# A change to a kernel

A Trainium2 kernel in raw Bass. Each change is traced through the code before it is run; then its result is given, and at the end why.

## The inputs

From the reference program:

~~~python
D_MODEL = 2048
BATCH = 1
SEQ = 256
DEPTH = 2
MIX_WIDTH = D_MODEL
A_HEAD_DIM = 64
A_WIDTH = 3 * D_MODEL // 8
A_Q_HEADS = A_WIDTH // A_HEAD_DIM
A_KV_HEADS = A_Q_HEADS // 3
A_GROUP = A_Q_HEADS // A_KV_HEADS
A_KV_WIDTH = A_KV_HEADS * A_HEAD_DIM
WINDOW = 128
ATTN_BLOCK = 128
ROPE_THETA = 500000.0
ROT_DIM = A_HEAD_DIM // 4
B_WIDTH = D_MODEL // 4
B_CONV_WIDTH = 31
C_HEAD_DIM = 128
C_HEADS = (MIX_WIDTH - A_WIDTH - B_WIDTH) // C_HEAD_DIM
C_WIDTH = C_HEADS * C_HEAD_DIM
C_CONV_WIDTH = 4
CHUNK = 64
EPS = 1e-6
MAX_POS_OFFSET = 4096
COL_SPLITS = (A_WIDTH, A_KV_WIDTH, A_KV_WIDTH, A_WIDTH,
              2 * B_WIDTH, B_WIDTH,
              3 * C_WIDTH, C_HEADS, C_HEADS, C_WIDTH)
IN_COLS = sum(COL_SPLITS)
EXPAND = 2
D_INNER = EXPAND * D_MODEL
PLE_DIM = 256
N_MIXERS = 2
POOL_WINDOWS = (2, 4, 8, 16)
N_POOL_GROUPS = len(POOL_WINDOWS)
POOL_GROUP_DIM = D_INNER // N_POOL_GROUPS
LRU_HEADS = 16
LRU_BLOCK = D_INNER // LRU_HEADS
CONV_WIDTH = 4
def setup_inputs(seed=0):
    out = dict(first_inputs(seed))
    for name, value in second_inputs(seed + 1).items():
        if name != "x":
            out[name + "_2"] = value
    return out
def setup_inputs(seed=0):
    import zlib
    import numpy as np
    out = dict(_drawn_inputs(seed))
    spreads = {}
    factors = {'norm_w': 2.894,
     'q_norm_w': 8.0,
     'k_norm_w': 8.0,
     'sinks': 18.051,
     'b_conv_b': 5.075,
     'b_ln_w': 8.0,
     'b_ln_b': 8.0,
     'b_pw_b': 6.482,
     'c_onorm_w': 5.056,
     'conv_b_2': 26.952,
     'lru_ba_2': 194.001,
     'lru_bx_2': 64.0,
     'g_ple_in_2': 32.84,
     'g_pre_2': 6.934,
     'g_post_2': 8.0,
     'pool_b_2': 8.0,
     'pool_scale_2': 8.0,
     'lru_wa_2': 4.732,
     'g_ple_out_2': 8.0}
    for name, (base, spread) in spreads.items():
        noise = np.random.default_rng([zlib.crc32(name.encode()), seed]).standard_normal(out[name].shape)
        drawn = base * np.exp(spread * noise) if base else spread * noise
        out[name] = __import__('jax').numpy.asarray(drawn.astype(out[name].dtype))
    for name, factor in factors.items():
        out[name] = (out[name] * factor).astype(out[name].dtype)
    return out
~~~

## The kernel

This version passes the check below. Parts that the changes do not touch are left out, as marked.

~~~python
import numpy as np
import concourse.bass as bass
from concourse import mybir
from contextlib import ExitStack
F32 = mybir.dt.float32
F32R = mybir.dt.float32r
I32 = mybir.dt.int32
ALU = mybir.AluOpType
ACT = mybir.ActivationFunctionType
AX = mybir.AxisListType
T = 256
NRAW = 3
NSPL = 3
SPLIT = ("w_in", "w_out", "w_in_2", "w_out_2", "w_ple_gate_2", "pool_w_2")
SLOT = 2048
LNEXP = "natural_log_exp_and_others"
def plan():
    ch = []
    def cols(name, l, c0, n, nkt=16, step=4):
# ... lines 20 to 35 left out
        for part, gs in ((late, (0, 1)), (soon, (0, 1)), (late + soon, (2,)), (late + soon, (3,))):
# ... lines 37 to 114 left out
def column_table():
    at, n = {}, 0
    for name, v in const_columns().items():
        at[name] = n
        n += v.shape[1]
    for name in CHAN:
        at[name] = n
        n += int(np.prod(SHAPE[name])) // 128
    for name in ROW:
        at[name] = n
        n += int(np.prod(SHAPE[name]))
# ... lines 126 to 160 stand in the diff
    ctx = ExitStack()
    with ctx:
        TB = ctx.enter_context(nc.sbuf_tensor("TB", [128, NT], F32))
        SM = ctx.enter_context(nc.sbuf_tensor("SM", [128, 800], F32))
        POSI = ctx.enter_context(nc.sbuf_tensor("POSI", [128, 8], I32))
        W = ctx.enter_context(nc.sbuf_tensor("W", [128, NRAW, SLOT], F32))
# ... lines 167 to 171 left out
        Q = ctx.enter_context(nc.sbuf_tensor("Q", [128, NQ], F32))
        q_at = NQ_BASE(nc, NQ)
        def over(name, off, shape, dt=F32):
            return nc.alloc_sbuf_tensor_at(name, shape, dt, offset=q_at + 4 * off)
        X = over("X", 10240, [128, 2, 2048])
# ... lines 177 to 181 left out
        DL = over("DL", 16384, [128, 8, 256], F32R)
        E = over("E", 14336, [128, 2, 2048])
# ... lines 184 to 197 stand in the diff
            return TB[:, AT[name]:AT[name] + n]
        def row(name, l):
# ... lines 200 to 226 stand in the diff
            i = side_at[0] % 4
            side_at[0] += 1
            return i, side_free[i]
        def sbank(i):
            return PS[:, 2048 + 512 * i:2560 + 512 * i]
        main_free = [None, None]
# ... lines 233 to 243 stand in the diff
        used = [0]
# ... lines 245 to 276 stand in the diff
                self.i = main_at[0] % 2
                main_at[0] += 1
                self.bank = [PS[:, 1024 * self.i + 512 * b:1024 * self.i + 512 * b + 512] for b in range(2)]
                self.free = main_free[self.i]
                self.src, self.src_toks, self.ncols, self.mode, self.nk, self.done = src, src_toks, ncols, mode, nk, 0
            def feed(self, kts=None, col=0, last_use=True, stride=None):
                c = used[0]
                name, l, k0, nk, c0, n = chunks[c]
                shape = lambda v: v.rearrange("p (k n) -> p k n", k=nk)
                if name in SPLIT:
# ... lines 287 to 293 stand in the diff
                    x = self.src(kt)
                    passes = ((lo, x[0]), (hi, x[1]), (hi, x[0])) if name in SPLIT else ((raw, x),)
                    for n_p, (w, s) in enumerate(passes):
                        first = self.done == 0 and n_p == 0
                        last = self.done == self.nk - 1 and n_p == len(passes) - 1
                        end = kl == nk - 1 and n_p == len(passes) - 1
                        if self.mode == "cm":
# ... lines 301 to 319 stand in the diff
                if last_use:
                    use(c, t)
                pump()
            def all(self):
                while self.done < self.nk:
# ... lines 325 to 333 left out
        def proj(ncols, mode="cm", nk=16):
            return Group(from_h, ht, ncols, mode, nk).all()
        x_tok = [xt] * 4
# ... lines 337 to 339 left out
        def sumsq(g, tok, scratch):
            for t in range(2):
                r = act(scratch, X[:, t, 512 * g:512 * g + 512], ACT.Square, tok, sq_war[0],
                        accum_out=SM[:, 4 * t + g:4 * t + g + 1])
            sq_war[0] = None
            return r
        def rstd_of(ssum, n, o, tok, eps="eps"):
            lnexp()
# ... lines 348 to 354 stand in the diff
            xtk = {}
            for g in range(4):
                for t in range(2):
                    xtk[g] = ts(xv[:, t, 512 * g:512 * g + 512], X[:, t, 512 * g:512 * g + 512], SM[:, 10 + t:11 + t],
                                None, ALU.mult, None, r, x_tok[g], xn_war)
            off = AT[gname] + 16 * l
            for k in range(0, 16, 2):
# ... lines 362 to 367 left out
                for j in range(2):
                    g_ap = TB[:, off + k + j:off + k + j + 1]
                    src = sbank(i)[:, 256 * j:256 * j + 256]
# ... lines 371 to 376 left out
        ROPE = SM[:, 64:64 + 32]
        sin_t = ROPE[:, 0:16].rearrange("p (t c) -> p t c", t=2)
        cos_t = ROPE[:, 16:32].rearrange("p (t c) -> p t c", t=2)
        def rope_tables():
# ... lines 381 to 387 stand in the diff
            C3 = float(np.float32(2 * np.pi - 6.28125 - float(np.float32(2 * np.pi - 6.28125))))
            MAGIC = 12582912.0
            lim = 3.1415925
            for shift, add, dst in ((0.0, 0.0, ROPE[:, 0:16]), (0.25, float(np.float32(np.pi / 2)), ROPE[:, 16:32])):
                b = ts(kk, ang, float(1 / (2 * np.pi)), shift, ALU.mult, ALU.add, b)
                b = ts(kk, kk, MAGIC, None, ALU.add, None, b)
# ... lines 394 to 396 left out
                b = stt(dst, kk, -C3, dst, ALU.mult, ALU.add, b)
                b = ts(dst, dst, add, lim, ALU.add, ALU.min, b)
                b = ts(dst, dst, -lim, None, ALU.max, None, b)
            return act(ROPE, ROPE, ACT.Sin, b)
        def softplus(o, x, s, n, tok):
            e_, z, q = s[:, 0:n], s[:, n:2 * n], s[:, 2 * n:3 * n]
# ... lines 403 to 409 stand in the diff
            for k in (15, 13, 11, 9, 7, 5, 3):
                a = stt(e_, e_, 1.0 / k, q, ALU.add, ALU.mult, a)
            a = stt(e_, e_, 1.0, z, ALU.add, ALU.mult, a)
            a = ts(e_, e_, 2.0, None, ALU.mult, None, a)
            return stt(o, x, 0.0, e_, ALU.max, ALU.add, a)
        RAW = sc(0, 18 * 259).rearrange("p (i c) -> p i c", i=18)
        CT = sc(4662, 4608).rearrange("p (i c) -> p i c", i=18)
        CQ, CK, CV = sc(4662, 1536), sc(4662 + 1536, 1536), sc(4662 + 3072, 1536)
        o0 = 4662 + 4608
        KB, EG, DS, DI, KD = (sc(o0, 1536), sc(o0 + 1536, 1536), sc(o0 + 3072, 1536), sc(o0 + 4608, 1536),
                              sc(o0 + 6144, 1536))
        SS, VN = CK, KB[:, 0:768]
        UU, TT_, XX = sc(0, 1536), sc(1536, 1536), sc(3072, 1536)
# ... lines 423 to 425 left out
        gs = SM[:, 128:512]
        c_free = [None]
        def delta_net(l, silu_tok, ba_tok, ba_bank_free):
# ... lines 429 to 441 left out
            g_t = tt(gg, gg, ea.unsqueeze(2).to_broadcast([128, 6, 2]), ALU.mult, a, e1)
            sq = sc(0, 3072)
            q1 = act(sq, sc(4662, 3072), ACT.Square, silu_tok)
            yield
            yield
            i, fr = side()
# ... lines 448 to 454 stand in the diff
            a1 = act(bw, gcs, ACT.Exp, a, scale=1.0, bias=0.0)
            bw_t = tt(bw, bw, gs[:, 0:12], ALU.mult, a1, b1)
            a2 = tt(kdw, gls, gcs, ALU.subtract, a)
# ... lines 458 to 599 left out
            for bk in range(3):
                cs = slice(512 * bk, 512 * bk + 512)
                for which in (0, 1):
                    i, fr = side()
                    bnk = sbank(i)
                    for j in range(4):
# ... lines 606 to 608 left out
                        p = mm(bnk[:, 128 * j:128 * j + 128], l_, r_, u_t, rv_t, rw_t, fr, start=(j == 0),
                               inc=(j == 3))
                    dst = (U2, WT)[which]
# ... lines 612 to 618 stand in the diff
            for c in range(4):
                half, p0 = c // 2, 64 * (c % 2)
                S = SS[:, 768 * (c % 2):768 * (c % 2) + 768]
                S2 = SS[:, 768 * ((c + 1) % 2):768 * ((c + 1) % 2) + 768]
                (i1, f1), (i2, f2) = side(), side()
                for h in range(6):
# ... lines 625 to 627 left out
                    p = mm(bnk[p0:p0 + 64, 128 * hh:128 * hh + 128], WT[:, us:us + 64], S[:, 128 * h:128 * h + 128],
                           s_t, uw_t, f1, f2, start=(hh == 0), inc=(h in (3, 5)))
# ... lines 630 to 679 left out
        c_done, zc_tok, zb_tok, za_tok, b_ready, a_done = [None], [None], [None], [None], [None], [None]
# ... lines 681 to 719 left out
        QK = sc(0, 2048)
        KR = sc(2048, 1024)
        AV = sc(3072, 512)
        QT = sc(3584, 1536)
        KT2 = sc(5120, 1024)
        AP_ = sc(6144, 4608)
        AS = sc(10752, 4608)
        SQ = sc(10752, 2048)
        def attention(l, qk_t, v_t):
# ... lines 729 to 735 stand in the diff
                for n0, n1, wn in ((0, 12, "q_norm_w"), (12, 16, "k_norm_w")):
                    v = qk3[:, 16 * t + n0:16 * t + n1, :]
                    b = tt(v, v, row(wn, l).unsqueeze(1).to_broadcast([128, n1 - n0, 64]), ALU.mult, a)
            q4 = QK.rearrange("p (t n d) -> p t n d", t=2, n=16)
            x1, x2 = q4[:, :, :, 0:8], q4[:, :, :, 8:16]
            cb = cos_t.unsqueeze(2).to_broadcast([128, 2, 16, 8])
            sb_ = sin_t.unsqueeze(2).to_broadcast([128, 2, 16, 8])
            r4 = [SQ[:, 256 * i:256 * i + 256].rearrange("p (t n d) -> p t n d", t=2, n=16) for i in range(4)]
# ... lines 744 to 747 left out
            tt(x1, r4[0], r4[1], ALU.subtract, c)
# ... lines 749 to 755 stand in the diff
            qt = QT.rearrange("p (i t) -> p i t", i=6)
            kt2 = KT2.rearrange("p (i t) -> p i t", i=4)
            for bk in range(5):
                i, fr = side()
                for j in range(2):
                    n = 2 * bk + j
                    for t in range(2):
                        src = q4[:, t, 2 * n:2 * n + 2, :].rearrange("p a d -> p (a d)") if n < 6 else \
                            kr[:, t, n - 6, :, :].rearrange("p r d -> p (r d)")
                        p = tp(sbank(i)[:, 256 * j + 128 * t:256 * j + 128 * t + 128], src, d, fr,
                               inc=(j == 1 and t == 1))
                dst = QT[:, 512 * bk:512 * bk + 512] if bk < 3 else KT2[:, 512 * (bk - 3):512 * (bk - 3) + 512]
# ... lines 768 to 772 left out
            m2 = sm[:, 32:56].rearrange("p (b h) -> p b h", b=2)
            nm = sm[:, 56:80].rearrange("p (b h) -> p b h", b=2)
            den = sm[:, 80:104].rearrange("p (b h) -> p b h", b=2)
            es = sm[:, 104:128].rearrange("p (b h) -> p b h", b=2)
            for h in range(12):
                i, fr = side()
                b0 = 64 * (h % 2)
                mm(sbank(i)[:, 0:128], qt[b0:b0 + 64, h // 2, 0:128], kt2[b0:b0 + 64, h // 3, 0:128], a, fr)
                p = mm(sbank(i)[:, 128:384], qt[b0:b0 + 64, h // 2, 128:256], kt2[b0:b0 + 64, h // 3, 0:256],
                       start=False, inc=True)
                s_t = stt(s3[:, h, :], sbank(i)[:, 0:384], 0.125, tbl("amask", 384), ALU.mult, ALU.add, p)
# ... lines 784 to 791 stand in the diff
            a = ts(nm, m2, -1.0, None, ALU.mult, None, a)
            ek = act(es, es, ACT.Exp, e0, scale=1.0, bias=0.0)
            for h in range(12):
                for b_, (c0, c1) in enumerate(((0, 128), (128, 384))):
# ... lines 796 to 802 stand in the diff
            yield
            for n in range(9):
                i, fr = side()
                for j in range(4):
                    u = 4 * n + j
                    p = tp(sbank(i)[:, 128 * j:128 * j + 128], AP_[:, 128 * u:128 * u + 128], a, fr, inc=(j == 3))
# ... lines 809 to 815 stand in the diff
                else:
# ... lines 817 to 819 left out
            x_tok[:] = [pool_dma(X[:, :, :], xsave.rearrange("(t p) c -> p t c", t=2), s_xr, n_xr, p)] * 4
            yield
            av = AV.rearrange("p (t d) -> p t d", t=2)
            for n in range(3):
                i, fr = side()
                for j in range(2):
                    for q in range(2):
# ... lines 827 to 831 left out
                        mm(o[:, 0:128], av[:, 0, vs], s3[:, h, 0:128], wa, wd, v_t, fr, start=(j == 0))
                        mm(o[:, 128:256], av[:, 0, vs], s3[:, h, 128:256], start=False, stop=False)
                        p = mm(o[:, 128:256], av[:, 1, vs], s3[:, h, 256:384], start=False,
                               inc=(j == 1 and q == 1))
                ya = Y[:, 2 * n:2 * n + 2, :].rearrange("p i c -> p (i c)")
# ... lines 837 to 842 stand in the diff
        for g in range(4):
            s_tok = sumsq(g, xt, sq_scr)
        XN = sc(0, 4096)
        h_all = norm_to_h("norm_w", 0, s_tok, XN, None)
        rope_tok[0] = rope_tables()
        y_read = [None]
# ... lines 849 to 855 stand in the diff
                e_ = act(RAW[:, i0:i0 + n, 3:259], bank_ap, ACT.Copy, p, start_free)
                return e_
            def conv_taps(i0, n, e_):
                lt = [e_] * n
                for k in range(4):
                    for m in range(n):
# ... lines 862 to 864 left out
                        else:
                            lt[m] = stt(CT[:, i0 + m, :], RAW[:, i0 + m, k:k + 256], wk, CT[:, i0 + m, :],
                                        ALU.mult, ALU.add, lt[m])
                return act(CT[:, i0:i0 + n, :], CT[:, i0:i0 + n, :], ACT.Silu, lt[-1])
            pend = None
            for i in range(5):
                g = proj(512) if i < 4 else proj(256, mode="cm+")
                es = [conv(4 * i + 2 * b, 2, g.bank[b].rearrange("p (a c) -> p a c", a=2), g.tok)
# ... lines 873 to 881 stand in the diff
                else:
# ... lines 883 to 885 left out
            sides.append(dn)
            zt = []
            for n, t0 in ((4, 10), (2, 14)):
                g = proj(128 * n)
                for b in range(n // 2):
# ... lines 891 to 897 stand in the diff
                         g1.tok, start_free)
            g1.free_with(ea)
            g2 = proj(512)
            for b in range(2):
                et = act(Y[:, 6 + 2 * b:8 + 2 * b, :], g2.bank[b].rearrange("p (a c) -> p a c", a=2), ACT.Tanh, g2.tok,
# ... lines 903 to 917 left out
            for i in range(2):
                g = proj(512, mode="tm")
                for t in range(2):
                    q_t = act(qv[:, t, 512 * i:512 * i + 512], g.bank[t], ACT.Copy, g.tok, c_done[0])
                g.free_with(q_t)
            g = proj(256, mode="tm")
# ... lines 924 to 932 stand in the diff
                b_t = stt(Y[:, 6 + m, :], g.bank[m // 2][:, 256 * (m % 2):256 * (m % 2) + 256],
                          tb("b_pw_b", 4 * l + m), Y[:, 6 + m, :], ALU.add, ALU.mult, g.tok, zb_tok[0])
# ... lines 935 to 949 left out
            for k in (10, 12, 14):
                ysplit(k, 2, c_done[0])
            mk = lambda: Group(from_h, lambda kt: y_tok[kt], 512, "tm", 16)
            ga, gb = mk(), mk()
# ... lines 954 to 960 stand in the diff
                gg_.all()
            def add_x(i, g):
                for t in range(2):
                    v = X[:, t, 512 * i:512 * i + 512]
                    x_tok[i] = tt(v, v, g.bank[t], ALU.add, g.tok, x_tok[i])
# ... lines 966 to 979 left out
        free = norm_to_h("norm_w", 1, s_tok, XN, a_done[0])
        s_tok = block1(1, [free, sp])
        free = norm_to_h("g_pre_2", 0, s_tok, XN, a_done[0])
        ZT = Q[:, 8192:10240].rearrange("p (i c) -> p i c", i=8)
        o_tok = [None]
        def out_part(g, y_t):
            for i in range(4):
                q = Group(lambda kt: (YH[:, kt - 8 * g, :], YL[:, kt - 8 * g, :]), lambda kt: y_t[kt - 8 * g], 512,
                          "tm", 8).all()
                for t in range(2):
# ... lines 990 to 992 left out
                    else:
                        o_tok[0] = tt(o, o, q.bank[t], ALU.add, q.tok, o_tok[0])
                q.free_with(o_tok[0])
            y_read[0] = q.tok
        def pool_layer(free):
            U = Q[:, 18432:19520].rearrange("p (i c) -> p i c", i=4)
# ... lines 999 to 1005 stand in the diff
                for i in range(2):
                    q = proj(512)
                    for b in range(2):
                        t = act(U[:, 2 * b:2 * b + 2, 16:272], q.bank[b].rearrange("p (a c) -> p a c", a=2), ACT.Copy,
                                q.tok, u_free[0], free)
                    q.free_with(t)
                    src, k = U, 1
                    tok = t
                    for s in range(g + 1):
                        dst = (A, B)[s % 2]
                        tok = tt(dst[:, :, 16:272], src[:, :, 16:272], src[:, :, 16 - k:272 - k], ALU.add, tok, z_)
                        src, k = dst, 2 * k
# ... lines 1018 to 1060 left out
        def lru_layer(free):
            RAWL = Q[:, 14336:15372].rearrange("p (i c) -> p i c", i=4)
            UC = Q[:, 15372:16396]
            R, IG, TA, SQ2 = (Q[:, 16396 + 1024 * k:17420 + 1024 * k] for k in range(4))
            ucv = UC.rearrange("p (i c) -> p i c", i=4)
            c8 = SM[:, 640:672]
            ng = SM[:, 672:704]
# ... lines 1068 to 1074 stand in the diff
            uct = {}
            def load_u(n):
                q = proj(512)
                for b in range(2):
                    t = act(RAWL[:, 2 * b:2 * b + 2, 3:259], q.bank[b].rearrange("p (a c) -> p a c", a=2), ACT.Copy,
# ... lines 1080 to 1104 left out
            def gates(n, zt):
# ... lines 1106 to 1127 left out
                b_ = tt(IG, IG, UC, ALU.mult, e_, uct[n])
                uc_rd[0] = [b_, t]
                a = stt(TA, SQ2, 1.0, TA, ALU.add, ALU.mult, a)
                a = ts(TA, TA, 0.0, None, ALU.max, None, a)
                a = act(TA, TA, ACT.Sqrt, a)
# ... lines 1133 to 1139 stand in the diff
                t = tt(zv, zv, TA.rearrange("p (i c) -> p i c", i=4), ALU.mult, s_, zt)
                y = split(YH[:, j0:j0 + 4, :], YL[:, j0:j0 + 4, :], zv, t, y_read[0], free)
# ... lines 1142 to 1155 left out
        def post(l, free):
            GP, GL, junk = Q[:, 8192:10240], Q[:, 18432:20480], Q[:, 20480:20992]
            PT = Q[:, 21760:22272].rearrange("p (k t) -> p k t", k=2)
            done = [o_tok[0], y_read[0]]
            h_read[0] = y_read[0]
            gt1 = pool_dma(GP, gpost_d[l:l + 1, :].to_broadcast([128, 2048]), s_g, n_g, o_tok[0])
            gt2 = pool_dma(GL, gplo_d[l:l + 1, :].to_broadcast([128, 2048]), s_g, n_g)
            gt = pool_dma(Q[:, 21760:22272], pT_d[:, 512 * l:512 * l + 512], s_g, n_g)
            for i in range(4):
# ... lines 1165 to 1171 stand in the diff
                q = Group(lambda kt: PT[:, kt, :], lambda kt: gt, 512, "tm", 2)
                q.feed(kts=range(2), col=512 * (i % 2), last_use=(i % 2 == 1))
                for t in range(2):
                    e_t = act(E[:, t, 512 * i:512 * i + 512], q.bank[t], ACT.Copy, q.tok, done)
# ... lines 1176 to 1183 left out
            for i in range(4):
                q = proj(512, mode="tm")
                cs = slice(512 * i, 512 * i + 512)
                for t in range(2):
                    g_ = act(O[:, t, cs], q.bank[t], ACT.Sigmoid, q.tok, ff)
                    m_ = tt(E[:, t, cs], E[:, t, cs], O[:, t, cs], ALU.mult, g_, e_t)
                    s1 = act(junk, E[:, t, cs], ACT.Square, m_, accum_out=SM[:, 4 * t + i:4 * t + i + 1])
# ... lines 1191 to 1197 stand in the diff
                cs = slice(512 * i, 512 * i + 512)
                for t in range(2):
                    x_tok[i] = stt(X[:, t, cs], E[:, t, cs], SM[:, 12 + t:13 + t], X[:, t, cs], ALU.mult, ALU.add,
                                   r, n_)
                if l == 0:
                    s_tok = sumsq(i, x_tok[i], junk)
            return s_tok
        pool_layer([free, a_done[0]])
        s_tok = post(0, None)
        free = norm_to_h("g_pre_2", 1, s_tok, XN, [x_tok[3]])
# ... lines 1208 to 1243 stand in the diff
            pe.play(e)
        @block.vector
        def _(e):
            dv.play(e)
        @block.scalar
        def _(e):
            ac.play(e)
def kernel(**inputs):
# ... lines 1252 to 1254 left out
    flat = {"lru_wa_2": arr["lru_wa_2"].reshape(1, 4096, 256), "lru_wx_2": arr["lru_wx_2"].reshape(1, 4096, 256),
# ... lines 1256 to 1258 left out
    wall = np.empty(total, np.float32)
    off = 0
    for name, l, k0, nk, c0, n in ch:
# ... lines 1262 to 1269 left out
    tab = np.ascontiguousarray(np.concatenate(cols, axis=1))
# ... lines 1271 to 1285 left out
~~~

## The check

Each version is built for the chip and then run in the instruction-level simulator with its race detector on. The run must end, and the outputs must be finite and agree with the reference within bounds. A version can fail by a data race, a semaphore race, a deadlock, NaN or inf, wrong values, a read of memory that it has not written, or a refusal by the build. The simulator fills memory that was never written with NaN and refuses most reads of bytes that still belong to an earlier tile.

## Change 1, to the kernel above

~~~diff
--- before.py
+++ after.py
@@ -126,35 +126,102 @@
     return at, n
 def NQ_BASE(nc, n):
     return nc.sbuf_base - 4 * n
+PE_STREAMS = ("main",)
+DV_STREAMS = ("prep", "main")
+AC_STREAMS = ("prep", "main")
+class Unit:
+    def __init__(self):
+        self.items, self.cost, self.sem, self.value, self.done, self.dma = [], 0.0, None, None, None, False
 class Eng:
-    def __init__(self, sem, chain=False):
-        self.sem, self.n, self.q, self.seen, self.chain = sem, 0, [], {}, chain
-    def wait(self, *toks):
-        for t in toks:
-            if t is None:
-                continue
-            if isinstance(t, list):
-                self.wait(*t)
-            elif self.seen.get(id(t[0]), 0) < t[1]:
-                self.seen[id(t[0])] = t[1]
-                self.q.append(("wait", t[0], t[1]))
-    def op(self, fn, *toks, inc=True, free=False):
-        self.wait(*toks)
-        if self.chain and self.n and not free:
-            self.wait((self.sem, self.n))
-        self.q.append(("op", fn, inc))
-        if inc:
-            self.n += 1
-            return (self.sem, self.n)
-        return None
+    def __init__(self, sem=None, chain=False, streams=("main",)):
+        self.sem, self.chain = sem, chain
+        self.q = {s: [] for s in streams}
+        self.open = {s: None for s in streams}
+        self.tail = {s: None for s in streams}
+        self.order = []
+    def op(self, fn, *toks, inc=True, free=False, stream="main", cost=500.0, sem=None, value=None):
+        if stream not in self.q:
+            stream = "main"
+        u = self.open[stream] or Unit()
+        waits = flat(toks)
+        if self.chain and not free and self.tail[stream] is not None:
+            waits.append(self.tail[stream])
+        u.items.append((waits, fn, cost))
+        if not inc:
+            self.open[stream] = u
+            return None
+        self.open[stream] = None
+        u.sem, u.value = sem or self.sem, value
+        self.q[stream].append(u)
+        if not free:
+            self.tail[stream] = u
+        return u
     def play(self, e):
-        for item in self.q:
-            if item[0] == "wait":
-                e.wait_ge(item[1], item[2])
-            elif item[2]:
-                item[1](e).then_inc(self.sem, 1)
-            else:
-                item[1](e)
+        seen = {}
+        for u in self.order:
+            for k, (waits, fn, _) in enumerate(u.items):
+                for w in waits:
+                    if seen.get(id(w.sem), 0) < w.value:
+                        seen[id(w.sem)] = w.value
+                        e.wait_ge(w.sem, w.value)
+                r = fn(e)
+                if k == len(u.items) - 1:
+                    r.then_inc(u.sem, 16 if u.dma else 1)
+def flat(toks):
+    out = []
+    for t in toks:
+        if isinstance(t, (list, tuple)):
+            out += flat(t)
+        elif t is not None:
+            out.append(t)
+    return out
+def arrange(engines):
+    free = [0.0] * len(engines)
+    while True:
+        best = None
+        for n, (en, _) in enumerate(engines):
+            cand = None
+            for pr, (s, q) in enumerate(en.q.items()):
+                if not q:
+                    continue
+                u, t, ok = q[0], free[n], True
+                for waits, _, cost in u.items:
+                    for w in waits:
+                        if w.done is None:
+                            ok = False
+                            break
+                        t = max(t, w.done)
+                    if not ok:
+                        break
+                if not ok:
+                    continue
+                key = (max(t - free[n] - 50.0, 0.0), pr)
+                if cand is None or key < cand[0]:
+                    cand = (key, t, s)
+            if cand is not None and (best is None or cand[1] < best[0]):
+                best = (cand[1], n, cand[2])
+        if best is None:
+            break
+        _, n, s = best
+        en, stall = engines[n]
+        u = en.q[s].pop(0)
+        t = free[n]
+        for waits, _, cost in u.items:
+            for w in waits:
+                t = max(t, w.done)
+            t += cost
+        free[n] = t
+        u.done = t + stall
+        en.order.append(u)
+        if u.value is None:
+            u.value = len(en.order)
+    for en, _ in engines:
+        assert not any(en.q.values())
+def size(ap):
+    n = 1
+    for k in ap.shape[1:]:
+        n *= int(k)
+    return n
 def program(nc, wall, tab, pos_d, pT_d, xin, gpost_d, gplo_d, xsave, out):
     chunks = plan()
     AT, NT = column_table()
@@ -184,14 +251,20 @@
         PS = ctx.enter_context(nc.psum_tensor("PS", [128, 4096], F32))
         def sem(n):
             return ctx.enter_context(nc.semaphore(n))
-        pe, dv, ac = Eng(sem("s_pe")), Eng(sem("s_dv"), chain=True), Eng(sem("s_ac"), chain=True)
+        pe = Eng(sem("s_pe"), streams=PE_STREAMS)
+        dv = Eng(sem("s_dv"), chain=True, streams=DV_STREAMS)
+        ac = Eng(sem("s_ac"), chain=True, streams=AC_STREAMS)
+        sy, po = Eng(), Eng()
+        at = ["main"]
+        def dma(q, dst, src, s, value, *toks):
+            u = q.op(lambda e: e.dma_start(dst, src), *toks, sem=s, value=value, cost=size(dst) * 512 / 360.0)
+            u.dma = True
+            return u
         s_slot = [sem(f"s_w{i}") for i in range(NRAW)]
         s_tab, s_x, s_xr, s_g, s_out, s_sp = sem("s_tab"), sem("s_x"), sem("s_xr"), sem("s_g"), sem("s_out"), sem("s_sp")
-        pool_q = []
         def pool_dma(dst, src, s, count, *toks):
-            pool_q.append((dst, src, s, toks))
             count[0] += 16
-            return (s, count[0])
+            return dma(po, dst, src, s, count[0], *toks)
         def tb(name, off=0, n=1):
             return TB[:, AT[name] + off:AT[name] + off + n]
         def tbl(name, n=128):
@@ -200,27 +273,35 @@
             w = SHAPE[name][1]
             return TB[:, AT[name] + l * w:AT[name] + (l + 1) * w]
         ident, ones = tbl("ident"), tbl("ones")
-        tabt, xt = (s_tab, 32), (s_x, 32)
+        dma(sy, X[:, 0, :], xin[0:128, :], s_x, 16)
+        xt = dma(sy, X[:, 1, :], xin[128:256, :], s_x, 32)
+        dma(sy, TB[:, :], tab, s_tab, 16)
+        tabt = dma(sy, POSI[:, 0:2], pos_d, s_tab, 32)
         n_xr, n_sp, n_g = [0], [0], [0]
         def sc(off, n):
             assert off + n <= NQ - 4096, (off, n)
             return Q[:, 4096 + off:4096 + off + n]
+        def dop(o, fn, *w, **k):
+            return dv.op(fn, *w, stream=at[0], cost=60 + size(o) / 0.96, **k)
+        def dop0(fn, *w, **k):
+            return dv.op(fn, *w, stream=at[0], **k)
         def tt(o, a, b, op, *w):
-            return dv.op(lambda e: e.tensor_tensor(o, a, b, op), *w)
+            return dop(o, lambda e: e.tensor_tensor(o, a, b, op), *w)
         def stt(o, a, s, b, op0, op1, *w):
-            return dv.op(lambda e: e.scalar_tensor_tensor(out=o, in0=a, scalar=s, in1=b, op0=op0, op1=op1), *w)
+            return dop(o, lambda e: e.scalar_tensor_tensor(out=o, in0=a, scalar=s, in1=b, op0=op0, op1=op1), *w)
         def ts(o, a, s1, s2, op0, op1, *w):
             if s2 is None:
-                return dv.op(lambda e: e.tensor_scalar(o, a, s1, None, op0), *w)
-            return dv.op(lambda e: e.tensor_scalar(o, a, s1, s2, op0, op1), *w)
+                return dop(o, lambda e: e.tensor_scalar(o, a, s1, None, op0), *w)
+            return dop(o, lambda e: e.tensor_scalar(o, a, s1, s2, op0, op1), *w)
         def act(o, a, f, *w, **k):
-            return ac.op(lambda e: e.activation(o, a, f, **k), *w)
+            return ac.op(lambda e: e.activation(o, a, f, **k), *w, stream=at[0], cost=190 + size(o) / 1.2)
         def lnexp():
-            ac.op(lambda e: e.preload_act_table_set(LNEXP), inc=False)
+            ac.op(lambda e: e.preload_act_table_set(LNEXP), inc=False, stream=at[0], cost=1300)
         def mm(o, l, r, *w, start=True, stop=True, inc=False):
-            return pe.op(lambda e: e.matmul(o, l, r, start=start, stop=stop, skip_group_check=True), *w, inc=inc)
+            return pe.op(lambda e: e.matmul(o, l, r, start=start, stop=stop, skip_group_check=True), *w, inc=inc,
+                         stream=at[0], cost=size(r) * (1 if r.dtype == F32R else 4) / 2.4)
         def tp(o, a, *w, inc=False):
-            return pe.op(lambda e: e.transpose(o, a, ident), *w, inc=inc)
+            return pe.op(lambda e: e.transpose(o, a, ident), *w, inc=inc, stream=at[0], cost=size(o) * 4 / 2.4)
         side_free = [None] * 4
         side_at = [0]
         def side():
@@ -233,11 +314,13 @@
         main_at = [0]
         sides = []
         def pump():
+            at[0] = "side"
             for g in list(sides):
                 try:
                     next(g)
                 except StopIteration:
                     sides.remove(g)
+            at[0] = "main"
         def finish(g):
             while g in sides:
                 pump()
@@ -245,32 +328,49 @@
         released = []
         raw_free = []
         part_tok = []
+        arrived = []
+        wall_at = [0]
+        def fetch():
+            while len(arrived) < len(chunks):
+                c = len(arrived)
+                before = None
+                if c >= NRAW:
+                    if len(raw_free) <= c - NRAW or raw_free[c - NRAW] is None:
+                        return
+                    before = raw_free[c - NRAW]
+                m, off = chunks[c][3] * chunks[c][5], wall_at[0]
+                arrived.append(dma(sy, W[:, c % NRAW, 0:m], wall[off:off + 128 * m].rearrange("(p f) -> p f", p=128),
+                                   s_slot[c % NRAW], 16 * (c // NRAW + 1), before))
+                wall_at[0] += 128 * m
         def prep():
             c = len(part_tok)
             if c >= len(chunks):
                 return
             name, l, k0, nk, c0, n = chunks[c]
-            arrived = (s_slot[c % NRAW], 16 * (c // NRAW + 1))
             if name not in SPLIT:
-                part_tok.append([arrived])
+                part_tok.append([arrived[c]])
                 raw_free.append(None)
                 return
             sl, m = c % NSPL, nk * n
             before = released[c - NSPL] if c >= NSPL else None
             raw, wh, wl = W[:, c % NRAW, 0:m], WH[:, sl, 0:m], WL[:, sl, 0:m]
-            a = ac.op(lambda e: e.activation(wh, raw, ACT.Copy), arrived, before, free=True)
-            b = dv.op(lambda e: e.tensor_tensor(wl, raw, wh.bitcast(F32), ALU.subtract), a, free=True)
+            a = ac.op(lambda e: e.activation(wh, raw, ACT.Copy), arrived[c], before, free=True, stream="prep",
+                      cost=190 + m / 1.2)
+            b = dv.op(lambda e: e.tensor_tensor(wl, raw, wh.bitcast(F32), ALU.subtract), a, free=True, stream="prep",
+                      cost=60 + m / 0.96)
             part_tok.append([a, b])
             raw_free.append(b)
+            fetch()
         def split(hi, lo, src, *toks):
-            a = ac.op(lambda e: e.activation(hi, src, ACT.Copy), *toks)
-            b = dv.op(lambda e: e.tensor_tensor(lo, src, hi.bitcast(F32), ALU.subtract), a)
+            a = act(hi, src, ACT.Copy, *toks)
+            b = tt(lo, src, hi.bitcast(F32), ALU.subtract, a)
             return [a, b]
         def use(c, t):
             used[0] += 1
             released.append(t)
             if raw_free[c] is None:
                 raw_free[c] = t
+                fetch()
             prep()
         class Group:
             def __init__(self, src, src_toks, ncols, mode, nk):
@@ -287,7 +387,7 @@
                     hi, lo = shape(WH[:, c % NSPL, 0:nk * n]), shape(WL[:, c % NSPL, 0:nk * n])
                 else:
                     raw = shape(W[:, c % NRAW, 0:nk * n])
-                pe.wait(part_tok[c], self.free)
+                lead = [part_tok[c], self.free]
                 kts = range(k0, k0 + nk) if kts is None else kts
                 for kl, kt in enumerate(kts):
                     tok = self.src_toks(kt)
@@ -301,19 +401,19 @@
                             m = self.ncols // 128
                             for j in range(m):
                                 t = mm(self.bank[j // 2][:, 256 * (j % 2):256 * (j % 2) + 256],
-                                       w[:, kl, col + 128 * j:col + 128 * j + 128], s, tok,
+                                       w[:, kl, col + 128 * j:col + 128 * j + 128], s, tok, lead,
                                        start=first and j % 2 == 0, stop=last, inc=end and j == m - 1)
                         elif self.mode == "cm+":
                             for j in range(2):
-                                mm(self.bank[0][:, 256 * j:256 * j + 256], w[:, kl, 128 * j:128 * j + 128], s, tok,
+                                mm(self.bank[0][:, 256 * j:256 * j + 256], w[:, kl, 128 * j:128 * j + 128], s, tok, lead,
                                    start=first and j == 0, stop=last)
                             for j in range(2):
                                 t = mm(self.bank[1][:, 16 * j:16 * j + 12], s[:, 128 * j:128 * j + 128],
-                                       w[:, kl, 256:268], start=first and j == 0, stop=last, inc=end and j == 1)
+                                       w[:, kl, 256:268], tok, lead, start=first and j == 0, stop=last, inc=end and j == 1)
                         else:
                             for j in range(2):
                                 t = mm(self.bank[j][:, 0:self.ncols], s[:, 128 * j:128 * j + 128],
-                                       w[:, kl, col:col + self.ncols], tok, start=first, stop=last,
+                                       w[:, kl, col:col + self.ncols], tok, lead, start=first, stop=last,
                                        inc=end and j == 1)
                     self.done += 1
                 self.tok = t
@@ -348,7 +448,7 @@
             a = act(o, ssum, ACT.Ln, tok, tabt, scale=1.0 / n, bias=tb(eps))
             return act(o, o, ACT.Exp, a, scale=-0.5, bias=0.0)
         def norm_to_h(gname, l, ss_tok, xn, xn_war):
-            a = dv.op(lambda e: e.tensor_reduce(SM[:, 8:10], SM[:, 0:8].rearrange("p (t g) -> p t g", t=2), AX.X,
+            a = dop0(lambda e: e.tensor_reduce(SM[:, 8:10], SM[:, 0:8].rearrange("p (t g) -> p t g", t=2), AX.X,
                                                 ALU.add), ss_tok)
             r = rstd_of(SM[:, 8:10], 2048, SM[:, 10:12], a)
             xv = xn.rearrange("p (t c) -> p t c", t=2)
@@ -381,7 +481,7 @@
             posf = SM[:, 12:14]
             ang = SM[:, 16:32]
             kk = SM[:, 32:48]
-            a = dv.op(lambda e: e.tensor_copy(posf, POSI[:, 0:2]), tabt)
+            a = dop0(lambda e: e.tensor_copy(posf, POSI[:, 0:2]), tabt)
             for t in range(2):
                 b = ts(ang[:, 8 * t:8 * t + 8], tbl("invf", 8), posf[:, t:t + 1], None, ALU.mult, None, a)
             C1, C2 = 6.28125, float(np.float32(2 * np.pi - 6.28125))
@@ -403,7 +503,7 @@
             a = act(e_, x, ACT.Abs, tok)
             a = act(e_, e_, ACT.Exp, a, scale=-1.0, bias=0.0)
             a = ts(z, e_, 2.0, None, ALU.add, None, a)
-            a = dv.op(lambda e: e.reciprocal(z, z), a)
+            a = dop0(lambda e: e.reciprocal(z, z), a)
             a = tt(z, z, e_, ALU.mult, a)
             a = tt(q, z, z, ALU.mult, a)
             a = ts(e_, q, 1.0 / 17, None, ALU.mult, None, a)
@@ -448,7 +548,7 @@
             b = sbank(i)
             mm(b[:, 0:12], tbl("cum"), gs[:, 12:24], g_t, fr)
             p = mm(b[:, 16:28], tbl("last"), gs[:, 12:24], start=False, inc=True)
-            a = dv.op(lambda e: e.tensor_copy(gs[:, 36:60].rearrange("p (a c) -> p a c", a=2),
+            a = dop0(lambda e: e.tensor_copy(gs[:, 36:60].rearrange("p (a c) -> p a c", a=2),
                                               b[:, 0:32].rearrange("p (a c) -> p a c", a=2)[:, :, 0:12]), p)
             side_free[i] = a
             gc_t = a
@@ -612,7 +712,7 @@
                     a = act(dst[:, cs], bnk, ACT.Copy, p, u_t, t_t)
                     side_free[i] = a
                     uw_t = a
-            s_t = dv.op(lambda e: e.memset(SS[:, 0:768], 0.0), u_t, uw_t)
+            s_t = dop0(lambda e: e.memset(SS[:, 0:768], 0.0), u_t, uw_t)
             yield
             EG4 = EG.rearrange("p (h t) -> p h t", h=6)
             o_rd = [None, None]
@@ -729,7 +829,7 @@
             qk3 = QK.rearrange("p (n d) -> p n d", d=64)
             sm = SM[:, 512:640]
             a = act(SQ, QK, ACT.Square, qk_t)
-            a = dv.op(lambda e: e.tensor_reduce(sm[:, 0:32], SQ.rearrange("p (n d) -> p n d", d=64), AX.X, ALU.add), a)
+            a = dop0(lambda e: e.tensor_reduce(sm[:, 0:32], SQ.rearrange("p (n d) -> p n d", d=64), AX.X, ALU.add), a)
             a = rstd_of(sm[:, 0:32], 64, sm[:, 0:32], a)
             a = tt(qk3, qk3, sm[:, 0:32].unsqueeze(2).to_broadcast([128, 32, 64]), ALU.mult, a)
             for t in range(2):
@@ -749,7 +849,7 @@
             c = tt(x2, r4[2], r4[3], ALU.add)
             kr = KR.rearrange("p (t n r d) -> p t n r d", t=2, n=4, r=2)
             for t in range(2):
-                d = dv.op(lambda e, t=t: e.tensor_copy(kr[:, t], q4[:, t, 12:16, :].unsqueeze(2).to_broadcast(
+                d = dop0(lambda e, t=t: e.tensor_copy(kr[:, t], q4[:, t, 12:16, :].unsqueeze(2).to_broadcast(
                     [128, 4, 2, 64])), c)
             yield
             yield
@@ -784,8 +884,8 @@
                 side_free[i] = s_t
                 if h == 5:
                     yield
-            a = dv.op(lambda e: e.tensor_reduce(m2[:, 0, :], s3[:, :, 0:128], AX.X, ALU.max), s_t)
-            a = dv.op(lambda e: e.tensor_reduce(m2[:, 1, :], s3[:, :, 128:384], AX.X, ALU.max), s_t)
+            a = dop0(lambda e: e.tensor_reduce(m2[:, 0, :], s3[:, :, 0:128], AX.X, ALU.max), s_t)
+            a = dop0(lambda e: e.tensor_reduce(m2[:, 1, :], s3[:, :, 128:384], AX.X, ALU.max), s_t)
             sk = row("sinks", l).unsqueeze(1).to_broadcast([128, 2, 12])
             a = tt(m2, m2, sk, ALU.max, a)
             e0 = tt(es, sk, m2, ALU.subtract, a)
@@ -796,7 +896,7 @@
                     e1 = act(p3[:, h, c0:c1], s3[:, h, c0:c1], ACT.Exp, a, bias=sm[:, 56 + 12 * b_ + h:57 + 12 * b_ + h],
                              scale=1.0, accum_out=sm[:, 80 + 12 * b_ + h:81 + 12 * b_ + h])
             a = tt(den, den, es, ALU.add, e1, ek)
-            a = dv.op(lambda e: e.reciprocal(den, den), a)
+            a = dop0(lambda e: e.reciprocal(den, den), a)
             tt(p3[:, :, 0:128], p3[:, :, 0:128], den[:, 0, :].unsqueeze(2).to_broadcast([128, 12, 128]), ALU.mult, a)
             a = tt(p3[:, :, 128:384], p3[:, :, 128:384], den[:, 1, :].unsqueeze(2).to_broadcast([128, 12, 256]),
                    ALU.mult)
@@ -809,7 +909,7 @@
                 if n % 2:
                     w = act(AS[:, 512 * n:512 * n + 512], sbank(i), ACT.Copy, p)
                 else:
-                    w = dv.op(lambda e, i=i, n=n: e.tensor_copy(AS[:, 512 * n:512 * n + 512], sbank(i)), p)
+                    w = dop0(lambda e, i=i, n=n: e.tensor_copy(AS[:, 512 * n:512 * n + 512], sbank(i)), p)
                 side_free[i] = w
                 if n % 2:
                     wa = w
@@ -837,6 +937,7 @@
                 a_done[0] = tt(ya, ya, sbank(i), ALU.mult, p, za_tok[0])
                 side_free[i] = a_done[0]
         rope_tok = [None]
+        fetch()
         for _ in range(NSPL - 1):
             prep()
         sq_scr = sc(0, 512)
@@ -849,7 +950,7 @@
         HB = sc(16950, 1144).rearrange("p (m c) -> p m c", m=4)
         def block1(l, start_free):
             c_free[0] = start_free
-            z0 = dv.op(lambda e: e.memset(RAW[:, :, 0:3], 0.0), start_free)
+            z0 = dop0(lambda e: e.memset(RAW[:, :, 0:3], 0.0), start_free)
             wo = AT["c_conv_w"] + 72 * l
             silus = []
             def conv(i0, n, bank_ap, p):
@@ -873,9 +974,9 @@
                       for b in range(2 if i < 4 else 1)]
                 if i == 4:
                     src = g.bank[1][:, 0:32].rearrange("p (t c) -> p t c", t=2)
-                    q1 = dv.op(lambda e: e.tensor_copy(gs[:, 120:132].rearrange("p (h t) -> p h t", h=6),
+                    q1 = dop0(lambda e: e.tensor_copy(gs[:, 120:132].rearrange("p (h t) -> p h t", h=6),
                                                        src[:, :, 0:6].rearrange("p t h -> p h t")), g.tok, start_free)
-                    q2 = dv.op(lambda e: e.tensor_copy(gs[:, 132:144].rearrange("p (h t) -> p h t", h=6),
+                    q2 = dop0(lambda e: e.tensor_copy(gs[:, 132:144].rearrange("p (h t) -> p h t", h=6),
                                                        src[:, :, 6:12].rearrange("p t h -> p h t")), g.tok)
                     g.free_with([es[-1], q2])
                     ba = [q1, q2]
@@ -891,7 +992,7 @@
                     zc_tok[0] = act(Y[:, t0 + 2 * b:t0 + 2 * b + 2, :], g.bank[b].rearrange("p (a c) -> p a c", a=2),
                                     ACT.Silu, g.tok, y_read[0])
                 g.free_with(zc_tok[0])
-            hz = dv.op(lambda e: e.memset(HB[:, :, 0:30], 0.0), start_free)
+            hz = dop0(lambda e: e.memset(HB[:, :, 0:30], 0.0), start_free)
             g1 = proj(512)
             for b in range(2):
                 ea = act(HB[:, 2 * b:2 * b + 2, 30:286], g1.bank[b].rearrange("p (a c) -> p a c", a=2), ACT.Copy,
@@ -924,9 +1025,9 @@
             for t in range(2):
                 v_t = act(AV[:, 256 * t:256 * t + 256], g.bank[t][:, 0:256], ACT.Copy, g.tok, c_done[0])
             g.free_with(v_t)
-            at = attention(l, [q_t, c_done[0]], v_t)
+            att = attention(l, [q_t, c_done[0]], v_t)
             finish(cf)
-            sides.append(at)
+            sides.append(att)
             acc = acc.rearrange("p (m c) -> p m c", m=4)
             g = Group(lambda kt: acc[:, kt, :], lambda kt: b_ready[0], 512, "cm", 4).all()
             for m in range(4):
@@ -954,7 +1055,7 @@
             for gg_ in (ga, gb):
                 for _ in range(3):
                     gg_.feed()
-            finish(at)
+            finish(att)
             for k in (0, 2, 4):
                 ysplit(k, 2, a_done[0])
             for gg_ in (ga, gb):
@@ -999,7 +1100,7 @@
             A = Q[:, 19520:20608].rearrange("p (i c) -> p i c", i=4)
             B = Q[:, 20608:21696].rearrange("p (i c) -> p i c", i=4)
             for b in (U, A, B):
-                z_ = dv.op(lambda e, b=b: e.memset(b[:, :, 0:16], 0.0), free)
+                z_ = dop0(lambda e, b=b: e.memset(b[:, :, 0:16], 0.0), free)
             u_free, d_free, z_free = [z_], [free], [free]
             d_tok, y_tok = {}, {}
             def load_u(g):
@@ -1068,7 +1169,7 @@
             a = ts(ng, TB[:, AT["lru_L_2"]:AT["lru_L_2"] + 32], -1.0, None, ALU.mult, None, free)
             a = softplus(c8, ng, SM[:, 704:800], 32, a)
             c8_t = ts(c8, c8, -8.0, None, ALU.mult, None, a)
-            z_ = dv.op(lambda e: e.memset(RAWL[:, :, 0:3], 0.0), free)
+            z_ = dop0(lambda e: e.memset(RAWL[:, :, 0:3], 0.0), free)
             raw_rd, uc_rd, z_rd = [z_], [free], {0: free, 1: free}
             wo = AT["conv_w_2"]
             y_tok = {}
@@ -1133,7 +1234,7 @@
                 a = tt(IG, IG, TA, ALU.mult, a, b_)
                 for j in range(4):
                     js = slice(256 * j, 256 * j + 256)
-                    s_ = dv.op(lambda e, js=js: e.tensor_tensor_scan(TA[:, js], R[:, js], IG[:, js], 0.0, ALU.mult,
+                    s_ = dop0(lambda e, js=js: e.tensor_tensor_scan(TA[:, js], R[:, js], IG[:, js], 0.0, ALU.mult,
                                                                      ALU.add), a)
                 j0 = 4 * (n % 2)
                 zv = ZT[:, j0:j0 + 4, :]
@@ -1165,7 +1266,7 @@
                 cs = slice(512 * i, 512 * i + 512)
                 for t in range(2):
                     s1 = act(junk, O[:, t, cs], ACT.Square, done, accum_out=SM[:, 4 * t + i:4 * t + i + 1])
-            a = dv.op(lambda e: e.tensor_reduce(SM[:, 8:10], SM[:, 0:8].rearrange("p (t g) -> p t g", t=2), AX.X,
+            a = dop0(lambda e: e.tensor_reduce(SM[:, 8:10], SM[:, 0:8].rearrange("p (t g) -> p t g", t=2), AX.X,
                                                 ALU.add), s1)
             r = rstd_of(SM[:, 8:10], 2048, SM[:, 12:14], a)
             for i in range(4):
@@ -1191,7 +1292,7 @@
                     n_ = tt(E[:, t, cs], E[:, t, cs], GL[:, cs], ALU.mult, s1, gt)
                 q.free_with(g_)
             h_read[0] = q.tok
-            a = dv.op(lambda e: e.tensor_reduce(SM[:, 8:10], SM[:, 0:8].rearrange("p (t g) -> p t g", t=2), AX.X,
+            a = dop0(lambda e: e.tensor_reduce(SM[:, 8:10], SM[:, 0:8].rearrange("p (t g) -> p t g", t=2), AX.X,
                                                 ALU.add), s1)
             r = rstd_of(SM[:, 8:10], 2048, SM[:, 12:14], a)
             for i in range(4):
@@ -1208,36 +1309,18 @@
         lru_layer([free, x_tok[3]])
         s_tok = post(1, None)
         assert used[0] == len(chunks) == len(released)
+        arrange([(pe, 60.0), (dv, 60.0), (ac, 60.0), (sy, 2000.0), (po, 2500.0)])
         block = ctx.enter_context(nc.Block())
         @block.sync
         def _(e):
-            e.dma_start(X[:, 0, :], xin[0:128, :]).then_inc(s_x, 16)
-            e.dma_start(X[:, 1, :], xin[128:256, :]).then_inc(s_x, 16)
-            e.dma_start(TB[:, :], tab).then_inc(s_tab, 16)
-            e.dma_start(POSI[:, 0:2], pos_d).then_inc(s_tab, 16)
-            off = 0
-            for c, (name, l, k0, nk, c0, n) in enumerate(chunks):
-                if c >= NRAW:
-                    e.wait_ge(raw_free[c - NRAW][0], raw_free[c - NRAW][1])
-                e.dma_start(W[:, c % NRAW, 0:nk * n], wall[off:off + 128 * nk * n].rearrange("(p f) -> p f", p=128)
-                            ).then_inc(s_slot[c % NRAW], 16)
-                off += 128 * nk * n
+            sy.play(e)
             for t in range(2):
-                e.wait_ge(x_tok[3][0], x_tok[3][1])
+                e.wait_ge(x_tok[3].sem, x_tok[3].value)
                 e.dma_start(out[128 * t:128 * t + 128, :], X[:, t, :]).then_inc(s_out, 16)
             e.wait_ge(s_out, 32)
         @block.gpsimd
         def _(e):
-            def wait(t):
-                if isinstance(t, list):
-                    for u in t:
-                        wait(u)
-                elif t is not None:
-                    e.wait_ge(t[0], t[1])
-            for dst, src, sm_, toks in pool_q:
-                for t in toks:
-                    wait(t)
-                e.dma_start(dst, src).then_inc(sm_, 16)
+            po.play(e)
             e.wait_ge(s_sp, n_sp[0])
         @block.tensor
         def _(e):
~~~

### Trace

1. Hunks in diff order.
 - `Eng`, `Unit`, `flat`, `arrange`, `size`: tokens become `Unit` objects. Queues become per-stream lists merged by a cost model. `play` emits waits and increments.
 - Set-up: `pe`, `dv`, `ac` get streams; `sy` and `po` are new engines; a `dma` helper feeds `s_x`, `s_tab`, `s_slot`, `s_xr`, `s_g`, `s_sp`.
 - `xt` and `tabt` become DMA units. `dop`, `dop0`, `act`, `mm`, `tp` pass a stream and a cost.
 - `pump` sets `at[0]` to "side". `fetch` creates the weight DMAs into `W`. `prep` writes `WH` and `WL` on stream "prep". `split` goes through `act` and `tt`. `use` calls `fetch`.
 - `feed`: `pe.wait(...)` becomes `lead` on each matmul.
 - `dv.op` becomes `dop0` in many places; `at` becomes `att` in `block1`; the sync and gpsimd blocks play their queues.

2. Which instructions can change place? `PE_STREAMS = ("main",)`, while `DV_STREAMS` and `AC_STREAMS` hold "prep" and "main". A "side" op meets `if stream not in self.q: stream = "main"`. Side and main work therefore stay in one list per engine, in program order. Only the two prep instructions per split chunk move against the rest. PE, `sy` and `po` have one list each and keep their order.

3. Are semaphore values right after the merge? `en.order.append(u)` then `u.value = len(en.order)`: the first unit on `dv` gets 1, the k-th gets k. `play` increments once per unit, on the last item, in that same order. With order M1, P, M2 the values are 1, 2, 3, and M2's chain wait is on M1, value 1. The old code would have waited for 2. M2 and P may now be in flight together, so their bytes matter: P reads `W` and `WH` and writes `WL` (on `ac` it writes `WH`), and printed main instructions on `dv` and `ac` touch none of these. The Trainium skill's page on PSUM calls the ScalarE and VectorE queues strict FIFO and says matmuls complete in program order. A prep without a chain wait already existed as `free=True`, and since these queues are strict FIFO, a lower value cannot be reached by a later unit first.

4. Can waits lose their value? DMA units carry `value` from birth; compute units get it in `arrange`, before any `play`. `seen` starts empty per engine and skips a wait only when the same semaphore was already waited to at least that value on that queue. That is sound.

5. Can the order deadlock? `arrange` takes a unit only if every `w.done` is set, so each dependency is already placed. Every queue is therefore consistent with one global order. Can `arrange` stop early and hit its assertion? A token exists only once its unit is closed, and streams are ordered by closing, so the earliest-closed unit remaining always qualifies. A unit left open would be lost: `lnexp` is `inc=False`, but in `rstd_of` the following `act(o, ssum, ACT.Ln, ...)` closes it. Matmul units close on `inc=end and ...`, and `end` is reached in every feed, before `pump()` lets a side generator in.

6. Does `fetch` always run ahead of `prep`? Start: `fetch()` makes chunks 0, 1, 2. Two `prep()` calls use `arrived[0]` and `arrived[1]`. If chunk 0 is split, `raw_free[0]` is set and chunk 3 is fetched; if not, `fetch` waits for `use(0)`. Middle: `use(c, t)` leads to prep of c+2, which needs `raw_free[c-1]`; chunk c-1 was used before c, so it is set, and either `use` or `prep` has called `fetch` since. Last: `c >= len(chunks)` returns and `fetch` stops at its bound. No index error.

7. Are the weight buffers safe? The DMA of chunk 3 into slot 0 waits `raw_free[0]`. For a split chunk that is `b`, which waits `a`, so both readers of `W` are done. For an unsplit chunk it is the last matmul's unit. Its value is 16*(3//3+1)=32 on `s_w0`, and chunk 0's full 16 has landed by then, since the reader waited for it. This meets the DMA page's warning about two in-flight DMAs sharing one semaphore. `s_x` and `s_tab` are shared by two DMAs, but only the full 32 is awaited. `wh` waits `released[c - NSPL]`, the last matmul on that slot, and `wl` follows through `a`.

8. Does every matmul still wait for its weights? "cm" has `s, tok, lead`; "cm+" has it on both loops, where the second loop used to rely on the first; "tm" has `tok, lead`. `lead` holds `part_tok[c]` and `self.free`, so the bank release is kept as well.

9. Does a missing edge appear? Formerly PE's wait on a prep token also implied all earlier main ACT and DVE work; now prep may sit earlier and imply less. Printed candidates follow.
 - `g.free_with([es[-1], q2])` names the last reader on each engine, and the main chains cover the earlier ones.
 - The reload of `X` (Q words 10240 to 14336) overlaps `AP_` (from Q 10240); it waits `p`, the last transpose of `AP_`, which itself waits `a`.
 - `AS` reuses `SQ`; its copies wait transposes that follow the DVE readers.
 - `QK` and `AV` wait `c_done[0]`.
 - `SM[:, 0:8]` is rewritten by `s1`, which waits `m_`, a DVE unit later than the reduce.
 - `n_` waits `s1`; `GP` and `GL` are covered by the `s_g` count of `gt`.
 Each printed pair has its own token. Several token arguments, such as `ff` and the end of the `Tanh` line, have their definitions left out, so a gap there cannot be excluded.

10. Pool DMAs: `gt2` and `gt` have no tokens and lean on queue issue behind `gt1`'s wait on `o_tok[0]`. `po` keeps that order, and a wait on the issuing queue does hold back later issues.

11. New names: `at` is a list in `program`, and `attention`'s object is now `att` at all three printed uses, so `at[0]` stays valid. `size` uses `ap.shape` and `r.dtype`, both properties of access patterns. `flat` would break on a bare (semaphore, number) pair; the printed ones, such as `xt` and `tabt`, are replaced, and the output wait uses `.sem` and `.value`. An old `.wait` call in a left-out line cannot be seen.

12. Table sets: `preload_act_table_set` sits in one unit with the `Ln`, so no prep Copy falls between. A Copy before the following `Exp` is harmless, because the ScalarE page lists copy as filler in every set.

13. Weighing: the arithmetic is unchanged, main order is unchanged, and only guarded prep work moves. The riskiest new access is prep's early write of `WH`/`WL`, closed by `before = released[c - NSPL]`, with its read closed by `arrived[c]`. The remaining doubt is a dependency in left-out lines that an old prep wait had hidden, which would appear as a data race. The forecast is a pass.

Verdict before the run: it passes the check (chance of passing: 80 in 100).

### Result

The version passed the check.

## Why change 1 passed

A near version failed with a data race:

~~~text
RaceCondition: Single-core race (core 0)
WRITE(W) without proper synchronization with prior op READ(W) which is PE instruction #2530, but this WRITE is only synchronized with PE instructions through #2481. The current op is SDMA packets on HWDGE queue of SP (qSPDynamicHW) engines 0,1,2,3,4,5,6,7,8,9,10,11,12,13,14,15 (#55 on engine 0).
Prior Instruction I-3590 :  PE Matmult wait:S[s_ac]>=147 out=[dt.float32@PS_set+1024:[[4096, 128], [1, 256]]] in=[dt.float32@Q_set+19456:[[22320, 128], [1, 256]], dt.float32@W_set:[[6144, 128], [1, 128]]] start_tensor_calc=True stop_tensor_calc=False tile_size=(128, 128) tile_position=(0, 0) 
[cut]
~~~

From that version to this one:

~~~diff
--- before.py
+++ after.py
@@ -331,13 +331,16 @@
         arrived = []
         wall_at = [0]
-        def fetch(*toks):
-            c = len(arrived)
-            if c >= len(chunks):
-                return
-            name, l, k0, nk, c0, n = chunks[c]
-            m, off = nk * n, wall_at[0]
-            arrived.append(dma(sy, W[:, c % NRAW, 0:m], wall[off:off + 128 * m].rearrange("(p f) -> p f", p=128),
-                               s_slot[c % NRAW], 16 * (c // NRAW + 1), *toks))
-            wall_at[0] += 128 * m
+        def fetch():
+            while len(arrived) < len(chunks):
+                c = len(arrived)
+                before = None
+                if c >= NRAW:
+                    if len(raw_free) <= c - NRAW or raw_free[c - NRAW] is None:
+                        return
+                    before = raw_free[c - NRAW]
+                m, off = chunks[c][3] * chunks[c][5], wall_at[0]
+                arrived.append(dma(sy, W[:, c % NRAW, 0:m], wall[off:off + 128 * m].rearrange("(p f) -> p f", p=128),
+                                   s_slot[c % NRAW], 16 * (c // NRAW + 1), before))
+                wall_at[0] += 128 * m
         def prep():
             c = len(part_tok)
@@ -358,5 +361,5 @@
             part_tok.append([a, b])
             raw_free.append(b)
-            fetch(b)
+            fetch()
         def split(hi, lo, src, *toks):
             a = act(hi, src, ACT.Copy, *toks)
@@ -368,5 +371,5 @@
             if raw_free[c] is None:
                 raw_free[c] = t
-                fetch(t)
+                fetch()
             prep()
         class Group:
@@ -935,6 +938,5 @@
                 side_free[i] = a_done[0]
         rope_tok = [None]
-        for _ in range(NRAW):
-            fetch()
+        fetch()
         for _ in range(NSPL - 1):
             prep()
~~~

The most breakable place is the refill of the raw ring `W`, because its slots are not freed in chunk order. A split chunk is freed when `prep` creates `b`, up to two chunks ahead of use. An unsplit chunk gets `raw_free.append(None)` and is freed only in `use`, after its last matmul.

Example: chunk k is unsplit and chunk k+1 is split. Preparing k+1 yields `b` before `use(k, t)`. In the near version `fetch(b)` then takes the next chunk, `c = len(arrived)`, which is k+3 and goes into k's slot. That DMA waits only for the subtraction of k+1, not for the matmuls still reading k.

The message fits. A write of `W` by the SP queue is ordered only through PE #2481, while PE #2530 still reads `W`. That matmul takes a `dt.float32` operand straight from `W_set`, so its chunk is unsplit. Which chunk it is the message does not name.

This version ties the wait to the slot: `before = raw_free[c - NRAW]`. It also returns while that entry is missing or `None`, and the `while` catches up once `use` sets it. The rule, that a refill must wait for the last reader of the chunk it overwrites, comes from the code.

On a chip. No chip run of this version is shown, and a pass in the simulator leaves that open.

The trace in hindsight. The forecast was right. Step 7 decided it: it ties the DMA of chunk 3 in slot 0 to `raw_free[0]`, for both kinds of chunk, and 16*(3//3+1)=32 recounts. Step 6 supplies the stop while an entry is unset: `use(c)` prepares c+2, and `arrived[c+2]` needs `raw_free[c-1]`. Neither step says that split and unsplit slots are freed out of order, which is where the near version broke. Step 13 called `WH`/`WL` the riskiest access; the near run points to `W`. Two details are false, without effect on the forecast: in step 11, `size` reads only `ap.shape`, and `r.dtype` is read in the cost of `mm`; in step 1, `dop0` passes a stream but no cost, so it takes the default of 500. Steps 9 and 11 left doubts about unseen lines, such as `ff` and a leftover `.wait`; the pass settles them for the simulator.

To carry over. When prefetches into a ring are issued from release events, check that each refill waits for the last reader of the very chunk whose slot it takes, with a hand trip in which a later chunk is released before an earlier one.
